# A change to a kernel

A Trainium2 kernel in raw Bass for eight cores. Each change is traced through the code before it is run; then its result is given, and at the end why.

## The inputs

From the reference program:

~~~python
D_MODEL = 1024
BATCH = 8
SEQ = 4096
DEPTH = 1
CHUNK = 64
D_MIX = D_MODEL
EPS = 1e-6
NEG_INF = -1e30
ATTN_WIDTH = D_MIX // 2
ATTN_HEAD_DIM = 64
ATTN_Q_HEADS = ATTN_WIDTH // ATTN_HEAD_DIM
ATTN_KV_HEADS = 2
ATTN_GROUP = ATTN_Q_HEADS // ATTN_KV_HEADS
WINDOW = 128
WINDOW_CHUNKS = WINDOW // CHUNK
ROPE_THETA = 10000.0
HGRN_WIDTH = D_MIX - ATTN_WIDTH
HGRN_EXPAND = 128
HGRN_HEADS = HGRN_WIDTH // HGRN_EXPAND
HGRN_KEY_DIM = HGRN_EXPAND
HGRN_VAL_DIM = HGRN_WIDTH // HGRN_HEADS
D_FF = 2816
FFN_RES_WEIGHT = 0.5
N_SUBLAYERS = 3
N_MOD = 3 * N_SUBLAYERS
PROJ_WIDTHS = (ATTN_WIDTH, ATTN_KV_HEADS * ATTN_HEAD_DIM, ATTN_KV_HEADS * ATTN_HEAD_DIM,
               HGRN_WIDTH, HGRN_WIDTH, HGRN_WIDTH, HGRN_WIDTH)
PROJ_OFFSETS = tuple(int(o) for o in np.cumsum(PROJ_WIDTHS)[:-1])
D_PROJ = int(sum(PROJ_WIDTHS))
kernel_name = "hybrid_swa_sink_hgrn2_macaron_block"
def setup_inputs(seed: int = 0) -> dict:
    key = jax.random.key(seed)
    ks = jax.random.split(key, 16)
    f32 = jnp.float32
    x = jax.random.normal(ks[0], (BATCH, SEQ, D_MODEL), f32)
    c = jax.random.normal(ks[1], (BATCH, D_MODEL), f32)
    offset = jax.random.randint(ks[2], (BATCH, 1), 0, 64, dtype=jnp.int32) * CHUNK
    positions = (offset + jnp.arange(SEQ, dtype=jnp.int32)[None, :]).astype(jnp.int32)
    w_cond = jax.random.normal(ks[3], (DEPTH, D_MODEL, N_MOD * D_MODEL), f32) * (0.5 * D_MODEL ** -0.5)
    b_cond = jax.random.normal(ks[4], (DEPTH, N_MOD * D_MODEL), f32) * 0.01
    norm_pre = 1.0 + 0.02 * jax.random.normal(ks[5], (DEPTH, N_SUBLAYERS, D_MODEL), f32)
    norm_post = 1.0 + 0.02 * jax.random.normal(ks[6], (DEPTH, N_SUBLAYERS, D_MODEL), f32)
    ffn_w_in = jax.random.normal(ks[7], (DEPTH, 2, D_MODEL, 2 * D_FF), f32) * (D_MODEL ** -0.5)
    ffn_w_out = jax.random.normal(ks[8], (DEPTH, 2, D_FF, D_MODEL), f32) * (D_FF ** -0.5)
    w_mix_in = jax.random.normal(ks[9], (DEPTH, D_MODEL, D_PROJ), f32) * (D_MODEL ** -0.5)
    w_mix_out = jax.random.normal(ks[10], (DEPTH, D_MIX, D_MODEL), f32) * (D_MIX ** -0.5)
    attn_sinks = jax.random.normal(ks[11], (DEPTH, ATTN_Q_HEADS), f32)
    hgrn_lb_logits = 1.0 + 0.1 * jax.random.normal(ks[12], (DEPTH + 1, HGRN_WIDTH), f32)
    hgrn_gnorm = 1.0 + 0.02 * jax.random.normal(ks[13], (DEPTH, HGRN_VAL_DIM), f32)
    return {"x": x, "c": c, "positions": positions, "w_cond": w_cond, "b_cond": b_cond,
            "norm_pre": norm_pre, "norm_post": norm_post, "ffn_w_in": ffn_w_in,
            "ffn_w_out": ffn_w_out, "w_mix_in": w_mix_in, "w_mix_out": w_mix_out,
            "attn_sinks": attn_sinks, "hgrn_lb_logits": hgrn_lb_logits, "hgrn_gnorm": hgrn_gnorm}
~~~

## The kernel

This version passes the check below. Parts that the changes do not touch are left out, as marked.

~~~python
import numpy as np
from contextlib import ExitStack
import ml_dtypes
import concourse.bass as bass
import concourse.mybir as mybir
from concourse.bass_utils import run_bass_kernel_spmd
F32 = mybir.dt.float32
BF16 = mybir.dt.bfloat16
I32 = mybir.dt.int32
AF = mybir.ActivationFunctionType
ALU = mybir.AluOpType
AX = mybir.AxisListType
S = 4096
D = 1024
DFF = 2816
NF = DFF // 128
TB = 512
# ... lines 18 to 23 left out
NCHUNK = 34
OUT_SPLIT = ((0, 2), (2, 6), (6, 10), (10, 14), (14, 18), (18, 22))
MG = dict(F=0, V=1, G=2, Y=3, Q=4, K=5, O0=6, O1=7)
MGW = dict(F=512, V=512, G=512, Y=512, Q=512, K=256, O0=512, O1=512)
# ... lines 28 to 30 left out
LAST = NJ - 1
# ... lines 32 to 40 left out
for _j in range(NJ):
    if NBK[_j] == 1:
        SEQ.append([(f, 0) for f in range(NF)])
    else:
        SEQ.append([(f, i) for i in range(2) for f in range(3)] + [(f, i) for f in range(3, NF) for i in range(2)])
# ... lines 46 to 49 left out
RI = {}
# ... lines 51 to 54 left out
        for _i in range(NBK[_j]):
            for _t in range(4):
                OI[_j, _n, _i, _t] = len(OI) + 1
    for _i in range(NBK[_j]):
        for _t in range(4):
            RI[_j, _i, _t] = len(RI) + 1
CI = {}
for _j in range(NJ):
    for _n, _i, _c in STEPS[_j]:
        if _i == NBK[_j] - 1 and _c < 5 and not (_j == LAST and _n == 1):
            CI[_j, _n, _c] = len(CI) + 1
NORMS = [("F", 0, 0), ("F", 0, 1), ("F", 1, 0), ("F", 1, 1), ("F", 2, 0)]
for _j in range(2, LAST):
    if next_mixer(_j) is not None:
        NORMS.append(("M", next_mixer(_j)))
    NORMS.append(("F", _j + 1, 0))
NQ = {key: q for q, key in enumerate(NORMS)}
MODS = [1, 0, 2, 4, 3, 5, 7, 6, 8]
MI = {v: i for i, v in enumerate(MODS)}
MOD_SUM = {}
MOD_PE = {}
MOD_FIN = {}
for _v, _sums, _pe, _fin in (
# ... lines 78 to 87 stand in the diff
    MOD_FIN[_fin] = _v
PE_AT = dict(qk=(0, 11), qkT=(3, 11), sc=(4, 11), pv=(6, 11), feat=(6, 11), k2T=(7, 11), st=(8, 11), rs=(9, 11), ro=(12, 11),
             cat=(48, 2), mo=(49, 2), F=(50, 2))
# ... lines 91 to 105 stand in the diff
        for _t in range(4):
            WHEN[_at, _name, _first + _dist * _t] = _t
RES_AT = {1: (0, 1, 3, 4), 2: (0, 1, 2, 3, 4, 5, 6, 7)}
def hev(q, dc):
    return dc + 1 if q == 0 else 4 + (q - 1) * 8 + dc + 1
def exi(tile, kb):
    return 2 * tile + kb
class Land:
    def __init__(self, h):
        self.h = h
        self.n = 0
    def next(self):
        self.n += 1
        return self.h, 16 * self.n
def build():
    nc = bass.Bass("TRN2", target_bir_lowering=False)
    def din(name, shape, dt=F32):
        return nc.dram_tensor(name, shape, dt, kind="ExternalInput").ap()
    x_d = din("x", [S, D])
    ccol_d = din("ccol", [128, 8])
    pos_d = din("pos", [128, NT], I32)
    wcond_d = din("w_cond", [9, 128, 8, D])
    bcol_d = din("b_col", [128, 9, 8])
    brow_d = din("b_row", [128, 3, D])
    npre_d = din("npre", [128, 3, 8])
    npost_d = din("npost", [128, 3, D])
    wf_d = din("w_ffn", [2, NCHUNK, 128, 2048])
    wm_d = din("w_mix", [8, 128, 4096])
    sinks_d = din("sinks", [128, 8])
# ... lines 135 to 140 left out
    out_d = nc.dram_tensor("out", [S, D], F32, kind="ExternalOutput").ap()
    x1_d = nc.dram_tensor("x1s", [S, D], F32).ap()
    x2_d = nc.dram_tensor("x2s", [S, D], F32).ap()
    rope_d = nc.dram_tensor("rope_s", [128, 2, NT * 32], F32).ap()
    wf_s = nc.dram_tensor("wf_s", [2, NCHUNK, 128, 2048], BF16).ap()
    wm_s = nc.dram_tensor("wm_s", [8, 128, 4096], BF16).ap()
    with ExitStack() as es:
        V, A, G_, P, SP = nc.vector, nc.scalar, nc.gpsimd, nc.tensor, nc.sync
# ... lines 149 to 155 left out
        s_cT, s_yo = sem("cat_transposed"), sem("mix_out")
# ... lines 157 to 159 left out
        s_yt, s_ee, s_xx, s_k2, s_sb = sem("y_tanh"), sem("exp_b"), sem("exp_minus_b"), sem("k2_moved"), sem("state_moved")
# ... lines 161 to 163 left out
        s_ff, s_gu, s_gs, s_scan = sem("forget"), sem("g_silu"), sem("g_scaled"), sem("log_cumsum")
        s_rope, s_den, s_cat = sem("rope"), sem("attn_den"), sem("attn_cat")
        s_q1, s_qt, s_dec, s_kt, s_x2, s_k2t = sem("q_silu"), sem("q_tilde"), sem("decay"), sem("k_tilde"), sem("x_decay"), sem("k2")
        s_st, s_scm, s_red, s_reps, s_cat2 = sem("state"), sem("scores_masked"), sem("rec_sumsq"), sem("rec_eps"), sem("rec_cat")
        s_ym, s_yeps, s_yres = sem("mix_scaled"), sem("mix_eps"), sem("mix_res")
# ... lines 169 to 172 left out
        d_wm, d_wf1 = sem("cast_wm"), sem("cast_wf1")
# ... lines 174 to 180 left out
        d_om = [Land(sem("om%d" % i)) for i in range(4)]
# ... lines 182 to 193 left out
        def at(name, shape, dt, off):
            n = 1
            for x in shape[1:]:
                n *= x
            n *= 2 if dt is BF16 else 4
            assert base + off + n <= limit, (name, base + off + n, limit)
            return nc.alloc_sbuf_tensor_at(name, shape, dt, offset=base + off)
        def take(name, shape, dt):
# ... lines 202 to 205 left out
            t = at(name, shape, dt, pos[0])
# ... lines 207 to 223 left out
        Gt = take("G", [128, 3, D], BF16)
        fw = [take("fw%d" % i, [128, 2048], BF16) for i in range(5)]
        act0 = take("act", [128, NF, TB], BF16)
        hF = take("hF", [128, 8, TB], BF16)
        xin = [take("xin%d" % i, [128, D], F32) for i in range(2)]
        xn = [take("xn%d" % i, [128, D], BF16) for i in range(4)]
        ob = [take("ob%d" % i, [128, D], F32) for i in range(4)]
        xre = [take("xre%d" % i, [128, D], F32) for i in range(2)]
# ... lines 232 to 234 left out
        R = pos[0]
# ... lines 236 to 240 left out
        lb = take("lnf", [128, 4, TB], F32)
        gs = take("gs", [128, 4, 512], BF16)
        gu = take("gu", [128, 512], F32)
        ta = take("ta", [128, TB], F32)
        ee = take("ee", [128, TB], F32)
        xx = take("xx", [128, TB], F32)
        qt = take("qt", [128, 2, TB], BF16)
        kt = take("kt", [128, TB], BF16)
        k2T = take("k2T", [128, TB], BF16)
        dec = take("dec", [128, 4, 8], F32)
        qkT = [take("qkT%d" % i, [128, 640], BF16) for i in range(3)]
        qkr = take("qkr", [128, 640], BF16)
        vbe = [take("vbe%d" % i, [128, 2, 65], BF16) for i in range(3)]
        PTs = take("PTs", [128, 2, 2, 512], BF16)
        cat_off = pos[0]
        cat = take("cat", [128, 4, D], BF16)
        catT = take("catT", [128, 8, 128], BF16)
        Sf = take("Sf", [128, 7, 128], F32)
        Sb = take("Sb", [128, 8, 128], BF16)
        carry = take("carry", [128, 4, 128], F32)
        k2 = take("k2c", [128, 4, 128], BF16)
        scm = [take("scm%d" % i, [128, 4, 128], BF16) for i in range(2)]
        cs = take("cs", [128, 2, 128], F32)
        dn = [take("dn%d" % i, [128, 2, 8], F32) for i in range(2)]
        ost = [take("ost%d" % i, [128, 8], F32) for i in range(2)]
# ... lines 266 to 273 stand in the diff
        fw.append(at("fw5", [128, 2048], BF16, R + 45056))
        acc = at("acc", [128, D], F32, R + 49152)
        brow = at("brow", [128, D], F32, R + 53248)
        npo = at("npo", [128, D], F32, R + 57344)
        rc = at("rc", [128, NT, 32], F32, R + 61440)
        act1 = at("act2", [128, NF, TB], BF16, R + 65536)
        ob2_off = R + 88064
        for i in range(4):
            ob.append(at("obb%d" % i, [128, D], F32, ob2_off + 4096 * i))
        ang, rr, kf, mk_ = (at(nm, [128, NT, 32], F32, ob2_off + 4096 * i) for i, nm in enumerate(("ang", "rr", "kf", "mk_")))
        tail = R + 104448
        posf = at("posf", [128, NT], F32, tail)
        posi = at("posi", [128, NT], I32, tail + 128)
        invf = at("invf", [128, 32], F32, tail + 256)
        ccol = at("ccol", [128, 8], F32, tail + 384)
        lbl = at("lbl", [128, 2, 4], F32, tail + 416)
        lbt = at("lbt", [128, 4], F32, tail + 448)
        fwe = [at("fwe%d" % i, [128, 2048], BF16, R + 4096 * i) for i in range(12)]
        hFs, acts = (hF, hF2), (act0, act1)
        MIX_END = MIX_LAG + NB
        FW = {}
        PREV = {}
        in_slot = {}
# ... lines 297 to 323 left out
        def released(j, c):
            if c < NF:
                return s_up, GI[j, c, NBK[j] - 1]
            n, ci = divmod(c - NF, 6)
            return (s_chunk, CI[j, n, ci]) if ci < 5 else (s_out, OI[j, n, NBK[j] - 1, 3])
        XIN = {}
# ... lines 330 to 335 left out
        XRE = {}
# ... lines 337 to 341 left out
        for n, key in enumerate(order):
# ... lines 343 to 346 left out
            if was is None:
                free = (s_xn, 8)
            elif was[0] == "O":
                free = (s_yres, was[1] * 4 + was[2] + 1)
            else:
                free = (s_ores, RI[was[1], was[2] // 4, was[2] % 4])
            XRE[key] = (xre[n % 2],) + d_xre[n % 2].next() + free
        OB = {}
        X1S = {}
        X2S = {}
# ... lines 357 to 367 left out
        for T in range(NT):
            X2S[T] = d_om[T % 4].next()
        MW = {}
# ... lines 371 to 378 left out
        def pe():
# ... lines 380 to 407 left out
            def gate(j, f, i, p):
                gi = GI[j, f, i]
                h = hFs[i]
                wt, land, value = FW[j, f]
                w3 = wt[:].rearrange("p (k c) -> p k c", c=256)
                P.wait_ge(land, value)
# ... lines 414 to 451 left out
            def out_chunk(j, n, i, ci, half):
                f0, f1 = OUT_SPLIT[ci]
                wt, land, value = FW[j, NF + n * 6 + ci]
                if half == 0:
                    P.wait_ge(land, value)
                    if n == 0:
                        P.wait_ge(s_act, GI[j, f1 - 1, i])
                for tt in (2 * half, 2 * half + 1):
                    if ci == 0:
                        out_free(j, n, i, tt)
                    for f in range(f0, f1):
                        mt = P.matmul(bank(tt), lhsT=acts[i][:, f, tt * 128:(tt + 1) * 128], rhs=wt[:, (f - f0) * 512:(f - f0 + 1) * 512],
                                      start=(f == 0), stop=(f == NF - 1))
# ... lines 465 to 468 left out
            def out_tile(j, tt):
                out_free(j, 1, 0, tt)
                for ci, (f0, f1) in enumerate(OUT_SPLIT):
                    wt, land, value = FW[j, NF + 6 + ci]
                    P.wait_ge(land, value)
                    for f in range(f0, f1):
                        mt = P.matmul(bank(tt), lhsT=acts[0][:, f, tt * 128:(tt + 1) * 128], rhs=wt[:, (f - f0) * 512:(f - f0 + 1) * 512],
                                      start=(f == 0), stop=(f == NF - 1))
                mt.then_inc(s_out, 1)
            def feat(b, m, name, c, done):
                wt, land, value = MW[m, name]
                P.wait_ge(land, value)
# ... lines 481 to 483 left out
            def tokn(b, m, name, tt, done):
                wt, land, value = MW[m, name]
                P.wait_ge(land, value)
# ... lines 487 to 489 left out
            def qk_proj(m, tt):
                wq, land, value = MW[m, "Q"]
                P.wait_ge(land, value)
                wk, land, value = MW[m, "K"]
                P.wait_ge(land, value)
# ... lines 495 to 499 left out
            def qk_T(T):
                P.wait_ge(s_rope, 6 * (T + 1))
# ... lines 502 to 533 left out
            def state_add(C):
# ... lines 535 to 538 left out
                for t in range(4):
                    for a in range(2):
                        mt = P.matmul(bank(X0 + a)[:, t * 128:(t + 1) * 128], lhsT=k2[a * 64:(a + 1) * 64, t, :],
# ... lines 542 to 563 left out
            def cat_T(T):
# ... lines 565 to 567 left out
                mt.then_inc(s_cT, 1)
            def mix_out(T):
                P.wait_ge(s_cc, T + 1)
                for n, name in enumerate(("O0", "O1")):
                    wt, land, value = MW[T // 4, name]
                    P.wait_ge(land, value)
# ... lines 574 to 721 left out
        def actp():
# ... lines 723 to 727 left out
            A.activation(out=ca[:], in_=ccol[:], func=AF.Tanh, scale=0.5).then_inc(s_misc_a, 1)
            def x_square(q, tt):
                t, land, value = XIN[q, tt]
                A.wait_ge(land, value)
# ... lines 732 to 734 left out
            def h_move(q, dcs, h, k):
                for dc in dcs:
# ... lines 737 to 739 left out
                    A.activation(out=h[:, dc, :], in_=bank16(b)[:, i * 512:(i + 1) * 512], func=AF.Identity,
                                 scale=a_col[:, k, dc:dc + 1], bias=sh_col[:, k, dc:dc + 1]).then_inc(s_hev, 1)
            def gate_tanh(j, f, i, p):
# ... lines 743 to 748 left out
                A.activation(out=tg[(gi - 1) % 2][:], in_=bank(2 * (p % 2)), func=AF.Tanh, scale=0.5).then_inc(s_tanh, 1)
            def out_square(j, n, i, tt):
                k = OI[j, n, i, tt]
                A.wait_ge(s_out, k)
                if k > 2:
                    A.wait_ge(s_osq, k - 2)
                A.activation(out=tg[k % 2][:], in_=bank(tt), func=AF.Square,
                             accum_out=est[(RI[j, i, tt] - 1) % 8][:, n:n + 1]).then_inc(s_osq, 1)
            def before(j, h):
                m, mn = mixer_of(j), next_mixer(j)
                if m is not None:
                    T0 = 4 * m
                    if h in (0, 2):
                        g_tanh(T0 + 2 + h // 2)
                    t = WHEN.get(("act", "sq", h))
                    if t is not None:
                        T = T0 + t
                        A.wait_ge(s_oo, T + 1)
                        A.wait_ge(s_gs, T0 + 4)
                        if T:
                            A.wait_ge(s_red, T)
                        A.activation(out=osq[:], in_=bank(Y1), func=AF.Square).then_inc(s_sq, 1)
                    t = WHEN.get(("act", "vb", h))
                    if t is not None:
                        T = T0 + t
# ... lines 774 to 790 stand in the diff
                        for kb in ((0, 1) if T else (1,)):
                            A.wait_ge(s_sc, exi(T, kb))
                            parts = ((0, 128, 0, 64), (64, 128, 64, 128)) if kb == 0 else ((0, 64, 0, 64), (0, 128, 64, 128))
                            b = X0 if kb == 0 else Y0
                            for p0, p1, q0, q1 in parts:
                                mt = A.activation(out=PTs[p0:p1, :, kb, :].rearrange("p g (j t) -> p g j t", t=128)[:, :, :, q0:q1],
                                                  in_=bank(b, 2)[p0:p1].rearrange("p (g j t) -> p g j t", g=2, t=128)[:, :, :, q0:q1],
                                                  func=AF.Exp, scale=0.125, bias=negc[p0:p1, 0:1])
                            mt.then_inc(s_ex, 1)
                    t = WHEN.get(("act", "yt", h))
                    if t is not None:
                        T = T0 + t
                        A.wait_ge(s_py, T + 1)
                        if T:
                            A.wait_ge(s_qt, T)
                        A.activation(out=ta[:], in_=bank(Y0), func=AF.Tanh, scale=0.5).then_inc(s_yt, 1)
                    t = WHEN.get(("act", "k2", h))
                    if t is not None:
                        A.wait_ge(s_kT, T0 + t + 1)
                        A.activation(out=k2[:], in_=bank16(Y1)[:, 0:512].rearrange("p (t d) -> p t d", d=128), func=AF.Copy).then_inc(s_k2, 1)
                    t = WHEN.get(("act", "sb0", h))
                    if t is not None:
                        T = T0 + t
# ... lines 814 to 818 left out
                    t = WHEN.get(("act", "sb", h))
# ... lines 820 to 823 left out
                    if t is not None:
                        A.wait_ge(s_cT, T0 + t + 1)
# ... lines 826 to 833 left out
                if mn is not None:
                    t = WHEN.get(("act", "ft", h))
                    if t is not None:
                        C = 4 * mn + t
                        A.wait_ge(s_pf, C + 1)
                        if t:
                            A.wait_ge(s_ff, C)
                        elif C:
                            A.wait_ge(s_qt, C)
                        A.activation(out=ta[:], in_=bank(Y0), func=AF.Tanh, scale=0.5).then_inc(s_ft, 1)
                    t = WHEN.get(("act", "xsq", h))
                    if t is not None:
                        x_square(NQ["M", mn], t)
                kind, d0, d1 = ACT_H.get(h, (None, 0, 0))
                if kind == "M" and mn is not None:
                    h_move(NQ["M", mn], range(d0, d1), hM, 1)
                elif kind == "F" and j < LAST:
                    h_move(NQ["F", j + 1, 0], range(d0, d1), hF, 0 if JOBS[j + 1][0] == 0 else 2)
                if h in FSQ and j < LAST:
                    x_square(NQ["F", j + 1, 0], FSQ[h])
                if j < LAST and NBK[j + 1] == 2 and h in (60, 62, 64, 66):
                    x_square(NQ["F", j + 1, 1], (h - 60) // 2)
                if mn is not None:
                    if h in ACT_V:
                        tt = ACT_V[h]
                        A.wait_ge(s_pv, 4 * mn + tt + 1)
                        A.activation(out=vt[:, tt, :], in_=bank((Y1, Y0, X0, X1)[tt]), func=AF.Copy).then_inc(s_vc, 1)
# ... lines 861 to 868 stand in the diff
                    if h in ACT_G:
                        g_tanh(4 * mn + ACT_G[h])
            def g_tanh(n):
                tt = n % 4
                A.wait_ge(s_pg, n + 1)
                if tt:
                    A.wait_ge(s_gs, n)
                elif n:
                    A.wait_ge(s_red, n)
                A.activation(out=gu[:], in_=bank((Y1, Y0)[tt % 2]), func=AF.Tanh, scale=0.5).then_inc(s_gt, 1)
            def setup(j, f):
                if j == 0 and f == 7:
                    A.wait_ge(s_mc, 2)
                    A.activation(out=lbt[:], in_=lbt[:], func=AF.Tanh, scale=0.5).then_inc(s_misc_a, 1)
                    A.wait_ge(s_mc, 3)
                    A.activation(out=esink[:], in_=esink[:], func=AF.Exp).then_inc(s_misc_a, 1)
                if j == 0 and f == 9:
                    A.wait_ge(s_rt, 18)
                    A.activation(out=kf[:], in_=rc[:], func=AF.Sin).then_inc(s_misc_a, 1)
                    A.activation(out=ang[:], in_=rr[:], func=AF.Sin).then_inc(s_misc_a, 1)
            for tt in range(4):
                x_square(0, tt)
            A.wait_ge(s_modc, 2)
# ... lines 892 to 915 left out
        def dve():
# ... lines 917 to 923 left out
            def x_eps(q, tt):
# ... lines 925 to 927 left out
                V.tensor_scalar(out=t[:, 1:2], in0=t[:, 0:1], scalar1=D * EPS, scalar2=None, op0=ALU.add).then_inc(s_xeps, 1)
# ... lines 929 to 983 left out
            def out_scale(j, n, i, tt):
# ... lines 985 to 990 left out
                if n == 1:
                    e = est[(RI[j, i, tt] - 1) % 8]
                    V.tensor_scalar(out=e[:, 2:3], in0=e[:, 0:1], scalar1=e[:, 1:2], scalar2=D * EPS, op0=ALU.add, op1=ALU.add).then_inc(s_oeps, 1)
            def out_res(j, i, tt):
                o = OB[j, i, tt][0]
                e = est[(RI[j, i, tt] - 1) % 8]
                x, land, value, _, _ = XRE["R", j, 4 * i + tt]
                V.wait_ge(s_opw, RI[j, i, tt])
                V.wait_ge(land, value)
# ... lines 1000 to 1005 left out
            def scan(C):
                c = C % 4
                V.wait_ge(s_ln, C // 4 + 1)
                V.tensor_tensor_scan(out=lb[:, c, :], data0=rmask[:], data1=lb[:, c, :], initial=0.0, op0=ALU.mult, op1=ALU.add).then_inc(s_scan, 1)
            def rope(T):
                m, tt = divmod(T, 4)
                V.wait_ge(CS[m][0], CS[m][1])
                V.wait_ge(s_vb, T + 1)
                if T:
                    V.wait_ge(s_qt, T)
                cb = cs[:, 0, tt * 32:(tt + 1) * 32].unsqueeze(1).broadcast_to([128, 10, 32])
                sb = cs[:, 1, tt * 32:(tt + 1) * 32].unsqueeze(1).broadcast_to([128, 10, 32])
                qk3 = bank(X0, 2)[:, 0:640].rearrange("p (h d) -> p h d", d=64)
                o3 = qkr[:].rearrange("p (h d) -> p h d", d=64)
                n = 6 * T
                V.tensor_tensor(out=ra, in0=qk3[:, :, 0:32], in1=cb, op=ALU.mult).then_inc(s_rope, 1)
                V.tensor_tensor(out=rb, in0=qk3[:, :, 32:64], in1=sb, op=ALU.mult).then_inc(s_rope, 1)
                V.wait_ge(s_rope, n + 2)
                V.tensor_tensor(out=o3[:, :, 0:32], in0=ra, in1=rb, op=ALU.subtract).then_inc(s_rope, 1)
                V.wait_ge(s_rope, n + 3)
                V.tensor_tensor(out=ra, in0=qk3[:, :, 32:64], in1=cb, op=ALU.mult).then_inc(s_rope, 1)
                V.tensor_tensor(out=rb, in0=qk3[:, :, 0:32], in1=sb, op=ALU.mult).then_inc(s_rope, 1)
                V.wait_ge(s_rope, n + 5)
                V.tensor_tensor(out=o3[:, :, 32:64], in0=ra, in1=rb, op=ALU.add).then_inc(s_rope, 1)
            def attn_norm(T):
# ... lines 1031 to 1038 stand in the diff
                                in1=esink[:].rearrange("p (b h) -> p b h", h=4), op=ALU.add).then_inc(s_den, 1)
                V.wait_ge(s_den, 2 * T + 1)
                V.reciprocal(out=d[:, 1, :], in_=d[:, 0, :]).then_inc(s_den, 1)
                V.wait_ge(s_den, 2 * T + 2)
                V.tensor_tensor(out=cat[:, tt, 0:512].rearrange("p (b h d) -> p b h d", h=4, d=64), in0=o4[:, :, :, 0:64],
                                in1=d[:, 1, :].rearrange("p (b h) -> p b h", h=4).unsqueeze(3).broadcast_to([128, 2, 4, 64]),
                                op=ALU.mult).then_inc(s_cat, 1)
            def q_tilde(C):
                V.wait_ge(s_yt, C + 1)
                V.scalar_tensor_tensor(out=ta[:], in0=ta[:], scalar=1.0, in1=bank(Y0), op0=ALU.add, op1=ALU.mult).then_inc(s_q1, 1)
                V.wait_ge(s_ee, C + 1)
                V.wait_ge(s_q1, C + 1)
                V.scalar_tensor_tensor(out=qt[:, C % 2, :], in0=ta[:], scalar=-QSC, in1=ee[:], op0=ALU.mult, op1=ALU.mult).then_inc(s_qt, 1)
            def decay(C):
                c = C % 4
                V.wait_ge(s_ee, C + 1)
                V.tensor_copy(out=dec[:, c, :], in_=ee[:].rearrange("p (n t) -> p n t", t=64)[:, :, 63]).then_inc(s_dec, 1)
                V.wait_ge(s_xx, C + 1)
                V.scalar_tensor_tensor(out=kt[:], in0=ff[:, c, :], scalar=1.0, in1=xx[:], op0=ALU.subtract, op1=ALU.mult).then_inc(s_kt, 1)
            def k2_make(C):
                c = C % 4
                V.wait_ge(s_kt, C + 1)
                V.tensor_tensor(out=xx[:].rearrange("p (n t) -> p n t", t=64), in0=xx[:].rearrange("p (n t) -> p n t", t=64),
                                in1=dec[:, c, :].unsqueeze(2).broadcast_to([128, 8, 64]), op=ALU.mult).then_inc(s_x2, 1)
                V.wait_ge(s_x2, C + 1)
                V.scalar_tensor_tensor(out=k2T[:], in0=ff[:, c, :], scalar=1.0, in1=xx[:], op0=ALU.subtract, op1=ALU.mult).then_inc(s_k2t, 1)
            def state(C):
# ... lines 1066 to 1068 left out
                    V.wait_ge(s_sb, 2 * C)
                else:
                    V.wait_ge(s_zero, 1)
                for n in range(8):
                    src = carry[:, c, :] if n == 0 else Sf[:, n - 1, :]
                    dst = carry[:, c, :] if n == 7 else Sf[:, n, :]
                    if n:
                        V.wait_ge(s_st, 8 * C + n)
                    if n == 7:
                        V.wait_ge(s_sb, 2 * C + 1)
                    V.scalar_tensor_tensor(out=dst, in0=src, scalar=dec[:, c, n:n + 1],
                                           in1=bank(X0 + n % 2)[:, (n // 2) * 128:(n // 2 + 1) * 128],
                                           op0=ALU.mult, op1=ALU.add).then_inc(s_st, 1)
            def mask(C):
                V.wait_ge(s_rs, C + 1)
                V.tensor_tensor(out=scm[C % 2][:], in0=bank(Y0).rearrange("p (t q) -> p t q", q=128),
                                in1=hmask[:].unsqueeze(1).broadcast_to([128, 4, 128]), op=ALU.mult).then_inc(s_scm, 1)
            def rec_sum(C):
                o = ost[C % 2]
                V.wait_ge(s_sq, C + 1)
                V.tensor_reduce(out=o[:, 0:4], in_=osq[:].rearrange("p (t e) -> p t e", e=128), axis=AX.X, op=ALU.add).then_inc(s_red, 1)
                V.wait_ge(s_red, C + 1)
                V.tensor_scalar(out=o[:, 4:8], in0=o[:, 0:4], scalar1=128 * EPS, scalar2=None, op0=ALU.add).then_inc(s_reps, 1)
# ... lines 1092 to 1097 stand in the diff
                                           op0=ALU.mult, op1=ALU.mult).then_inc(s_cat2, 1)
            def mix_scale(T):
                V.wait_ge(s_ysq, T + 1)
                V.tensor_tensor(out=om[T % 4], in0=bank(X0, 2), in1=Gt[:, 1, :], op=ALU.mult).then_inc(s_ym, 1)
                e = yst(T)
                V.tensor_scalar(out=e[:, 2:3], in0=e[:, 0:1], scalar1=D * EPS, scalar2=None, op0=ALU.add).then_inc(s_yeps, 1)
            def mix_res(T):
                x, land, value, _, _ = XRE["O", T // 4, T % 4]
                V.wait_ge(s_ypw, T + 1)
                V.wait_ge(land, value)
                V.wait_ge(s_ym, T + 1)
                V.scalar_tensor_tensor(out=om[T % 4], in0=om[T % 4], scalar=yst(T)[:, 2:3], in1=x[:], op0=ALU.mult, op1=ALU.add).then_inc(s_yres, 1)
            def forget(C):
                c = C % 4
                V.wait_ge(s_ft, C + 1)
                if C >= 4:
                    V.wait_ge(s_k2t, C - 3)
                V.tensor_scalar(out=ff[:, c, :], in0=ta[:], scalar1=c01[:, 1, c:c + 1], scalar2=c01[:, 0, c:c + 1],
                                op0=ALU.mult, op1=ALU.add).then_inc(s_ff, 1)
            def g_gate(n):
                tt = n % 4
                V.wait_ge(s_gt, n + 1)
                V.scalar_tensor_tensor(out=gu[:], in0=gu[:], scalar=1.0, in1=bank((Y1, Y0)[tt % 2]), op0=ALU.add, op1=ALU.mult).then_inc(s_gu, 1)
                V.wait_ge(s_gu, n + 1)
                if n >= 4 and tt == 0:
                    V.wait_ge(s_cat2, 4 * n)
                V.tensor_tensor(out=gs[:, tt, :].rearrange("p (c e) -> p c e", e=128), in0=gu[:].rearrange("p (c e) -> p c e", e=128),
                                in1=gnb[:].unsqueeze(1).broadcast_to([128, 4, 128]), op=ALU.mult).then_inc(s_gs, 1)
            def rope_tables(part):
# ... lines 1127 to 1163 left out
            def before(j, h):
                m, mn = mixer_of(j), next_mixer(j)
                if m is not None:
# ... lines 1167 to 1169 left out
                    if h == 0:
                        scan(T0)
                    t = WHEN.get(("dve", "rsum", h))
                    if t is not None:
                        rec_sum(T0 + t)
                    t = WHEN.get(("dve", "rcat", h))
                    if t is not None:
                        rec_cat(T0 + t)
                    t = WHEN.get(("dve", "rope", h))
                    if t is not None:
                        rope(T0 + t)
                    t = WHEN.get(("dve", "dec", h))
                    if t is not None:
                        decay(T0 + t)
                    t = WHEN.get(("dve", "k2", h))
                    if t is not None:
                        k2_make(T0 + t)
                    t = WHEN.get(("dve", "an", h))
                    if t is not None:
                        attn_norm(T0 + t)
                    t = WHEN.get(("dve", "qtl", h))
                    if t is not None:
                        q_tilde(T0 + t)
                    t = WHEN.get(("dve", "state", h))
                    if t is not None:
                        state(T0 + t)
                    t = WHEN.get(("dve", "mask", h))
                    if t is not None:
                        mask(T0 + t)
                    t = WHEN.get(("dve", "scan", h))
                    if t is not None and t < 3:
                        scan(T0 + t + 1)
# ... lines 1202 to 1231 left out
            def residuals(j, f):
                if j and f in RES_AT[NBK[j - 1]]:
                    k = RES_AT[NBK[j - 1]].index(f)
# ... lines 1235 to 1244 left out
            def mods(j, ph, s):
                if (j, ph, s) in MOD_SUM:
                    v, q = MOD_SUM[j, ph, s]
                    t, land, value = mod_land[v, q]
                    V.wait_ge(land, value)
# ... lines 1250 to 1329 left out
        def pool():
            def x_root(q, tt):
                n = 4 * q + tt
                G_.wait_ge(s_xeps, n + 1)
                t = st[n % 8][:, 1:2]
                G_.tensor_tensor(out=t, in0=t, in1=mhalf[:, 0:1], op=ALU.pow).then_inc(s_xpw, 1)
            def out_root(j, i, tt):
                n = RI[j, i, tt]
                G_.wait_ge(s_oeps, n)
                t = est[(n - 1) % 8][:, 2:3]
                G_.tensor_tensor(out=t, in0=t, in1=mhalf[:, 0:1], op=ALU.pow).then_inc(s_opw, 1)
            def rec_root(C):
                G_.wait_ge(s_reps, C + 1)
                t = ost[C % 2][:, 4:8]
                G_.tensor_tensor(out=t, in0=t, in1=mhalf[:, 0:4], op=ALU.pow).then_inc(s_rpw, 1)
            def mix_root(T):
                G_.wait_ge(s_yeps, T + 1)
                t = yst(T)[:, 2:3]
                G_.tensor_tensor(out=t, in0=t, in1=mhalf[:, 0:1], op=ALU.pow).then_inc(s_ypw, 1)
            def cast(c):
                t, land, _ = FW[0, c]
                if c < 6:
                    k = (5, 5, 6, 6, 7, 7)[c]
                    G_.wait_ge(d_stg[k].h, 16)
                    if c == 5:
                        G_.wait_ge(s_acc, 16)
                else:
                    free, value = released(0, c - 6)
                    G_.wait_ge(free, value)
                    G_.wait_ge(WB[c - 6][0], WB[c - 6][1])
                G_.dma_start(out=t[:, 0:width(c)], in_=wf_d[0, c, :, 0:width(c)]).then_inc(land, 16)
            def roots(j, h):
                m, mn = mixer_of(j), next_mixer(j)
                t = WHEN.get(("dve", "rsum", h))
                if m is not None and t is not None:
                    rec_root(4 * m + t)
                t = WHEN.get(("dve", "ms", h))
                if m is not None and t is not None:
                    mix_root(4 * m + t)
                t = WHEN.get(("dve", "xeps", h))
                if mn is not None and t is not None:
                    x_root(NQ["M", mn], t)
                if j < LAST:
                    if h - 1 in FSQ:
                        x_root(NQ["F", j + 1, 0], FSQ[h - 1])
                    if NBK[j + 1] == 2 and h in (60, 62, 64):
                        x_root(NQ["F", j + 1, 1], (h - 60) // 2)
            G_.wait_ge(s_setup, 2)
            for tt in range(4):
                x_root(0, tt)
            for c in range(6):
# ... lines 1381 to 1387 stand in the diff
                    if NBK[j] == 2 and j and p == 0:
                        x_root(NQ["F", j, 1], 3)
                    if i != NBK[j] - 1:
                        continue
                    roots(j, 2 * f)
                    roots(j, 2 * f + 1)
                    if j == 0 and f + 6 < NCHUNK:
# ... lines 1395 to 1404 stand in the diff
                        G_.wait_ge(OB[1, 1, s_][1], OB[1, 1, s_][2])
                    for t in vbe:
                        G_.memset(t[:], 1.0)
                    G_.memset(carry[:], 0.0)
                    G_.memset(PTs[:], 0.0).then_inc(s_zero, 1)
                for s, (nn, i, ci) in enumerate(STEPS[j]):
                    if NBK[j] == 1:
                        roots(j, 44 + 2 * s)
                        roots(j, 45 + 2 * s)
                    else:
                        roots(j, 44 + s)
                    if j == LAST and nn == 1:
                        out_root(j, 0, ci)
# ... lines 1418 to 1423 stand in the diff
                    G_.wait_ge(s_out, OI[1, 1, 0, 0])
                    G_.dma_start(out=wm_s[7], in_=wm_d[7]).then_inc(d_wm, 16)
        def sp():
            def load_x(q, tt):
                kind, blk = NORMS[q][0], None
                t, land, _ = XIN[q, tt]
                if kind == "M":
                    tile, src = NORMS[q][1] * 4 + tt, x1_d
                    SP.wait_ge(X1S[tile][0], X1S[tile][1])
                else:
                    fi, blks = JOBS[NORMS[q][1]]
                    tile, src = blks[NORMS[q][2]] * 4 + tt, (x_d, x2_d)[fi]
                    if fi:
                        SP.wait_ge(X2S[tile][0], X2S[tile][1])
                if q == 1:
                    SP.wait_ge(s_xn, tt + 1)
                elif q:
                    SP.wait_ge(s_xn, 4 + tt + 1 if q == 2 and tt < 2 else 4 * q + tt - 1)
                SP.dma_start(out=t[:], in_=src[tile * 128:(tile + 1) * 128, :]).then_inc(land, 16)
            def load_res(j, r):
                tile = JOBS[j][1][r // 4] * 4 + r % 4
                t, land, _, free, value = XRE["R", j, r]
                SP.wait_ge(free, value)
                SP.dma_start(out=t[:], in_=src_of(j)[0][tile * 128:(tile + 1) * 128, :]).then_inc(land, 16)
            def load_mres(m, tt):
                tile = 4 * m + tt
                t, land, _, free, value = XRE["O", m, tt]
                SP.wait_ge(free, value)
# ... lines 1452 to 1457 left out
            def store_mres(T):
                SP.wait_ge(s_yres, T + 1)
                SP.dma_start(out=x2_d[T * 128:(T + 1) * 128, :], in_=om[T % 4]).then_inc(X2S[T][0], 16)
            def load_w(j, c):
# ... lines 1462 to 1465 left out
                if was is not None:
                    free, value = released(was[0], was[1])
                    SP.wait_ge(free, value)
# ... lines 1469 to 1475 left out
                if (j, c) == (6, 0):
                    SP.wait_ge(d_wf1, 16 * 17)
                SP.dma_start(out=t[:, 0:width(c)], in_=wf_s[JOBS[j][0], c, :, 0:width(c)]).then_inc(land, 16)
# ... lines 1479 to 1525 left out
            for j in range(NJ):
                m, mn = mixer_of(j), next_mixer(j)
                for p, (f, i) in enumerate(SEQ[j]):
# ... lines 1529 to 1536 left out
                    if j == 0:
                        SP.wait_ge(FW[0, f][1], FW[0, f][2])
                        SP.dma_start(out=wf_s[0, f], in_=FW[0, f][0][:]).then_inc(WB[f][0], 16)
# ... lines 1540 to 1548 left out
                    if j:
                        ats = RES_AT[NBK[j - 1]]
# ... lines 1551 to 1569 left out
                for s, (n, i, ci) in enumerate(STEPS[j]):
                    k = s // NBK[j]
                    if s and not (j == LAST and n == 1):
                        n_, i_, ci_ = STEPS[j][s - 1]
                        was = (j, NF + 6 * n_ + ci_)
                    else:
                        i_, was = NBK[j] - 1, (j, NF - 1)
                    if i_ == NBK[j] - 1 and was in FOLLOWS and FOLLOWS[was][0] and not (j == LAST and n == 1):
                        load_w(*FOLLOWS[was])
                    if j == 0 and i == 0:
                        c = NF + 6 * n + ci
                        SP.wait_ge(FW[0, c][1], FW[0, c][2])
                        SP.dma_start(out=wf_s[0, c, :, 0:width(c)], in_=FW[0, c][0][:, 0:width(c)]).then_inc(WB[c][0], 16)
# ... lines 1583 to 1595 left out
                    if mn is not None:
# ... lines 1597 to 1605 left out
                        elif k == 10:
                            if mn == 0:
                                SP.wait_ge(d_ropest, 32)
                            else:
                                SP.wait_ge(s_rope, 6 * 4 * mn)
# ... lines 1611 to 1620 left out
            for tt in range(4):
                o, land, value, _ = OB[LAST, 0, tt]
# ... lines 1623 to 1640 left out
def _consts():
# ... lines 1642 to 1650 left out
    return dict(ident=ident, hmask=hm.astype(bf), rmask=rmask.astype(bf), invf=invf)
# ... lines 1652 to 1654 left out
def make_in_maps(x, c, positions, w_cond, b_cond, norm_pre, norm_post, ffn_w_in, ffn_w_out,
# ... lines 1656 to 1659 left out
    for fi in range(2):
        win = np.asarray(ffn_w_in[0, fi], f)
        wout = np.asarray(ffn_w_out[0, fi], f)
        for i in range(NF):
# ... lines 1664 to 1673 left out
    cols = dict(F=np.arange(1280, 1792), V=np.arange(1792, 2304), G=np.arange(2304, 2816), Y=np.arange(768, 1280), Q=qcols,
                K=np.arange(512, 768))
# ... lines 1676 to 1680 left out
    bc = np.asarray(b_cond[0], f).reshape(9, D)
    shared = dict(
        w_cond=np.ascontiguousarray(np.asarray(w_cond[0], f).reshape(8, 128, 9, D).transpose(2, 1, 0, 3)),
        b_col=np.ascontiguousarray(bc.reshape(9, 8, 128).transpose(2, 0, 1)),
        b_row=np.ascontiguousarray(np.broadcast_to(bc[[2, 5, 8]][None], (128, 3, D))),
        npre=np.ascontiguousarray(np.asarray(norm_pre[0], f).reshape(3, 8, 128).transpose(2, 0, 1)),
        npost=np.ascontiguousarray(np.broadcast_to(np.asarray(norm_post[0], f)[None], (128, 3, D))),
# ... lines 1688 to 1693 left out
    for b in range(8):
        m = dict(shared)
# ... lines 1696 to 1705 left out
~~~

## The check

Each version is built for the chip and then run in the instruction-level simulator with its race detector on. The run must end, and the outputs must be finite and agree with the reference within bounds. A version can fail by a data race, a semaphore race, a deadlock, NaN or inf, wrong values, a read of memory that it has not written, or a refusal by the build. The simulator fills memory that was never written with NaN and refuses most reads of bytes that still belong to an earlier tile.

## Change 1, to the kernel above

~~~diff
--- before.py
+++ after.py
@@ -78,10 +78,10 @@
         (2, [(0, "g", 8), (0, "g", 9), (0, "g", 10), (0, "g", 11)], (0, "g", 12), (0, "g", 13)),
         (4, [(0, "g", 16), (0, "g", 18), (0, "g", 20), (0, "o", 2)], (0, "o", 8), (0, "o", 9)),
         (3, [(0, "o", 12), (0, "o", 14), (0, "o", 16), (0, "o", 18)], (0, "o", 20), (0, "o", 21)),
-        (5, [(1, "g", 2), (1, "g", 3), (1, "g", 4), (1, "g", 5)], (1, "g", 6), (1, "g", 7)),
-        (7, [(1, "g", 8), (1, "g", 9), (1, "g", 10), (1, "g", 11)], (1, "g", 12), (1, "g", 13)),
-        (6, [(1, "g", 14), (1, "g", 15), (1, "g", 16), (1, "g", 17)], (1, "g", 18), (1, "g", 19)),
-        (8, [(1, "o", 2), (1, "o", 4), (1, "o", 6), (1, "o", 8)], (1, "o", 10), (1, "o", 11))):
+        (5, [(1, "g", 4), (1, "g", 6), (1, "g", 8), (1, "g", 10)], (1, "g", 11), (1, "g", 12)),
+        (7, [(1, "g", 13), (1, "g", 15), (1, "g", 17), (1, "g", 19)], (1, "g", 20), (1, "g", 21)),
+        (6, [(1, "o", 0), (1, "o", 3), (1, "o", 6), (1, "o", 9)], (1, "o", 10), (1, "o", 11)),
+        (8, [(1, "o", 12), (1, "o", 15), (1, "o", 18), (1, "o", 21)], (1, "o", 22), (1, "o", 23))):
     for _q, _at in enumerate(_sums):
         MOD_SUM[_at] = (_v, _q)
     MOD_PE[_pe] = _v
@@ -91,15 +91,16 @@
 PE_NORM = {44: ("M", (0, 1)), 45: ("M", (2,)), 46: ("M", (3,)), 57: ("F", (0,)), 58: ("F", (1,)), 59: ("F", (2, 3))}
 PE_V = {60: 0, 61: 1, 62: 2, 63: 3}
 PE_G = {64: 0, 65: 1, 67: 2}
-ACT_AT = dict(vb=(1, 11), qc=(4, 11), ee=(4, 11), ex=(5, 11), yt=(7, 11), k2=(8, 11), sb0=(8, 11), sb=(11, 11), sq=(13, 11),
+ACT_AT = dict(vb=(1, 11), qc=(4, 11), ee=(3, 11), ex=(5, 11), yt=(7, 11), k2=(8, 11), sb0=(8, 11), sb=(11, 11), sq=(13, 11),
               xsq=(5, 9), cc=(49, 2), ysq=(50, 2), ft=(51, 2))
 ACT_H = {45: ("M", 0, 4), 47: ("M", 4, 8), 58: ("F", 0, 2), 59: ("F", 2, 4), 60: ("F", 4, 8)}
 ACT_V = {61: 0, 62: 1, 63: 2, 64: 3}
 ACT_G = {65: 0, 66: 1}
-DVE_AT = dict(rope=(1, 11), an=(7, 11), qtl=(8, 11), dec=(5, 11), k2=(6, 11), state=(9, 11), scan=(10, 11), mask=(10, 11), rsum=(14, 11), rcat=(15, 11),
+DVE_AT = dict(rope=(1, 11), an=(7, 11), qtl=(8, 11), dec=(5, 11), k2=(6, 11), state=(9, 11), scan=(10, 11), mask=(10, 11), rsum=(13, 11), rcat=(14, 11),
               xeps=(6, 9), xn=(7, 9), forget=(52, 2), ms=(51, 2), mr=(53, 2))
 DVE_G = {66: 0, 67: 1}
 FSQ = {47: 0, 48: 1, 53: 2, 54: 3}
+CASTS = {2: (14, 24, 29), 3: (4, 11, 18, 25, 30), 4: (4, 11, 18, 25, 30), 5: (4, 11, 18, 25)}
 WHEN = {}
 for _at, _tab in (("pe", PE_AT), ("act", ACT_AT), ("dve", DVE_AT)):
     for _name, (_first, _dist) in _tab.items():
@@ -266,8 +267,8 @@
         ra = ee[:, 0:320].rearrange("p (h d) -> p h d", d=32)
         rb = xx[:, 0:320].rearrange("p (h d) -> p h d", d=32)
         osq = gu
-        om = [lb[:, 2 * i:2 * i + 2, :].rearrange("p a t -> p (a t)") for i in range(2)]
-        om += [at("om%d" % i, [128, D], F32, cat_off + 4096 * i)[:] for i in range(2)]
+        om = [at("om0", [128, D], F32, cat_off)[:], lb[:, 0:2, :].rearrange("p a t -> p (a t)"),
+              lb[:, 2:4, :].rearrange("p a t -> p (a t)"), at("om3", [128, D], F32, cat_off + 4096)[:]]
         stg_off = (24576, 32768, 40960, 0, 8192, 16384, 65536, 73728)
         stg = [at("stg%d" % i, [128, 2, D], F32, R + o) for i, o in enumerate(stg_off)]
         hF2 = at("hF2", [128, 8, TB], BF16, R + 36864)
@@ -774,17 +775,18 @@
                         A.wait_ge(s_qk, T + 1)
                         A.activation(out=vbe[T % 3][:, :, 0:64], in_=bank(X1)[:, 128:256].rearrange("p (g d) -> p g d", d=64),
                                      func=AF.Copy).then_inc(s_vb, 1)
+                    t = WHEN.get(("act", "ee", h))
+                    if t is not None:
+                        T = T0 + t
+                        A.wait_ge(s_rope, 6 * T + 6)
+                        A.wait_ge(s_scan, T + 1)
+                        A.activation(out=ee[:], in_=lb[:, t, :], func=AF.Exp).then_inc(s_ee, 1)
+                        A.activation(out=xx[:], in_=lb[:, t, :], func=AF.Exp, scale=-1.0).then_inc(s_xx, 1)
                     t = WHEN.get(("act", "qc", h))
                     if t is not None:
                         T = T0 + t
                         A.wait_ge(s_qT, T + 1)
                         A.activation(out=qkT[T % 3][:], in_=bank16(X0)[:, 0:640], func=AF.Copy).then_inc(s_qc, 1)
-                    t = WHEN.get(("act", "ee", h))
-                    if t is not None:
-                        T = T0 + t
-                        A.wait_ge(s_scan, T + 1)
-                        A.activation(out=ee[:], in_=lb[:, t, :], func=AF.Exp).then_inc(s_ee, 1)
-                        A.activation(out=xx[:], in_=lb[:, t, :], func=AF.Exp, scale=-1.0).then_inc(s_xx, 1)
                     t = WHEN.get(("act", "ex", h))
                     if t is not None:
                         T = T0 + t
@@ -861,8 +863,8 @@
                     if h == 62:
                         A.wait_ge(s_ff, 4 * mn + 4)
                         if m is not None:
-                            A.wait_ge(X2S[4 * m][0], X2S[4 * m][1])
                             A.wait_ge(X2S[4 * m + 1][0], X2S[4 * m + 1][1])
+                            A.wait_ge(X2S[4 * m + 2][0], X2S[4 * m + 2][1])
                         for c in range(4):
                             mt = A.activation(out=lb[:, c, :], in_=ff[:, c, :], func=AF.Ln)
                         mt.then_inc(s_ln, 1)
@@ -1031,8 +1033,7 @@
                 tt = T % 4
                 d = dn[T % 2]
                 if T >= 4 and tt == 0:
-                    V.wait_ge(X2S[T - 2][0], X2S[T - 2][1])
-                    V.wait_ge(X2S[T - 1][0], X2S[T - 1][1])
+                    V.wait_ge(X2S[T - 4][0], X2S[T - 4][1])
                 V.wait_ge(s_at, T + 1)
                 o4 = bank(X0, 2).rearrange("p (b c) -> p b c", c=512)[:, :, 0:260].rearrange("p b (h e) -> p b h e", e=65)
                 V.tensor_tensor(out=d[:, 0, :].rearrange("p (b h) -> p b h", h=4), in0=o4[:, :, :, 64],
@@ -1092,6 +1093,8 @@
             def rec_cat(C):
                 c = C % 4
                 V.wait_ge(s_rpw, C + 1)
+                if C >= 4 and c == 0:
+                    V.wait_ge(X2S[C - 1][0], X2S[C - 1][1])
                 for t in range(4):
                     V.scalar_tensor_tensor(out=cat[:, t, 512 + c * 128:512 + (c + 1) * 128], in0=bank(Y1)[:, t * 128:(t + 1) * 128],
                                            scalar=ost[C % 2][:, 4 + t:5 + t], in1=gs[:, t, c * 128:(c + 1) * 128],
@@ -1381,7 +1384,10 @@
                 cast(c)
             for tt in range(4):
                 x_root(1, tt)
-            n = 0
+            n = [0]
+            def cast_second():
+                G_.dma_start(out=wf_s[1, 2 * n[0]:2 * n[0] + 2], in_=wf_d[1, 2 * n[0]:2 * n[0] + 2]).then_inc(d_wf1, 16)
+                n[0] += 1
             for j in range(NJ):
                 m, mn = mixer_of(j), next_mixer(j)
                 for p, (f, i) in enumerate(SEQ[j]):
@@ -1395,10 +1401,9 @@
                         cast(f + 6)
                     if j == 1 and f % 3 == 2:
                         G_.dma_start(out=wm_s[f // 3], in_=wm_d[f // 3]).then_inc(d_wm, 16)
-                    if 2 <= j <= 5 and f % 4 == 2 and f < 20 and n < 17:
+                    if f in CASTS.get(j, ()):
                         G_.wait_ge(s_gate, GI[j, f, 0])
-                        G_.dma_start(out=wf_s[1, 2 * n:2 * n + 2], in_=wf_d[1, 2 * n:2 * n + 2]).then_inc(d_wf1, 16)
-                        n += 1
+                        cast_second()
                 if j == 2:
                     G_.wait_ge(s_up, GI[2, NF - 1, 0])
                     for s_ in (0, 1, 2, 3):
@@ -1418,6 +1423,10 @@
                     elif ci == 5 and nn == 1:
                         for tt in range(4):
                             out_root(j, i, tt)
+                    if NF + s in CASTS.get(j, ()):
+                        free, value = released(j, NF + s)
+                        G_.wait_ge(free, value)
+                        cast_second()
                     if j == 0 and i == 1 and NF + 6 * nn + ci + 6 < NCHUNK:
                         cast(NF + 6 * nn + ci + 6)
                 if j == 1:
~~~

### Trace

1. Hunks in order.
   - Mods 5, 7, 6, 8 move later in job 1, the last finishing at `(1, "o", 23)`.
   - `ee` goes from half 4 to 3, `rsum` from 14 to 13, `rcat` from 15 to 14. `CASTS` is new.
   - `om[0]` now lies on `cat_off`, `om[1]` on `lb[:, 0:2]`, `om[2]` on `lb[:, 2:4]`, `om[3]` on `cat_off + 4096`.
   - The exp pair is placed ahead of `qc` and gains `A.wait_ge(s_rope, 6 * T + 6)`.
   - Before the Ln, the waits become `X2S[4m+1]` and `X2S[4m+2]`.
   - `attn_norm` waits only for `X2S[T - 4]`; `rec_cat` waits for `X2S[C - 1]` when c is 0.
   - The Pool's second weight cast runs through `cast_second` at the `CASTS` places, some in the output phase.

2. Mods: do the places exist? Job 1 has two blocks, so twelve chunks give 24 steps, 0 to 23, and (1, "o", 23) is the last. Gate places up to 21 exist, as NF is 22. How the mod loads share staging buffers is in lines left out, so nothing is concluded about that.

3. Exp at half 3. `ee` and `xx` hold `ra` and `rb` during rope. Rope(T) runs on VectorE at half 1 + 11t and increments `s_rope` six times, so `A.wait_ge(s_rope, 6 * T + 6)` covers the last read of `ra` and `rb`. Are the earlier readers of `ee` done? q_tilde(T-1) is covered by rope's own `V.wait_ge(s_qt, T)`. decay(T-1) and k2_make(T-1) read these buffers, and rope(T) follows them on VectorE; its wait on `s_qt` comes after q_tilde at half 8, later than both (halves 5 and 6). scan(T) is issued at half 10 of the preceding tile, or at half 0 for t = 0, before half 3. Neither VectorE wait depends on the ScalarE `qc`. No cycle shows here.

4. `rsum` and `rcat`, t = 0: PE `ro` at 12, ScalarE `sq` at 13, VectorE `rsum` at 13, Pool root at 13, `rcat` at 14. For t = 3: 45, 46, 46, 47, and cat_T(0) is at 48. Each link has its semaphore (`s_oo`, `s_sq`, `s_reps`, `s_rpw`). Moving a consumer one half earlier leaves every producer at a lower or equal half.

5. Cast counts: 3 + 5 + 5 + 4 = 17 calls, two chunks each, 34 = NCHUNK. `SP.wait_ge(d_wf1, 16 * 17)` is therefore reached. The output places 24, 29, 25, 30 map to s = 2, 7, 3, 8; ci = 2, 1, 3, 2, all below 5, so `CI` has the keys. The last call is at job 5, s = 3. Exactly where SP loads (6, 0) depends on `FOLLOWS`, which is left out.

6. The new homes of `om`, forward direction (store finished before reuse).
   - `cat` is [128, 4, 1024] bf16, 2048 bytes per tile: tile 0 at 0, 1 at 2048, 2 at 4096, 3 at 6144. `om[0]` takes 4096 bytes, tiles 0 and 1; `om[3]` takes tiles 2 and 3.
   - attn_norm(T) with tt = 0 first writes tile 0 at half 7 after `X2S[T - 4]`, the store of `om[0]`; tile 1 follows at half 18.
   - rec_cat(c = 0) at half 14 writes all four tiles after `X2S[C - 1]`, the store of `om[3]`; attn_norm for tile 2 comes at half 29, later on VectorE.
   - Ln overwrites all of `lb` after the stores of `om[1]` and `om[2]`. These three waits match the three homes.

7. The reverse direction: is `cat` finished with before `om[0]` is written? `PE_AT` gives cat=(48,2), mo=(49,2). PE order is cat_T(0) at 48, mix_out(0) at 49, cat_T(1) at 50, mix_out(1) at 51, cat_T(2) at 52, mix_out(2) at 53, cat_T(3) at 54. cat_T(1) reads tile 1, bytes 2048 to 4095.
   mix_scale(0) comes at VectorE half 51: `V.wait_ge(s_ysq, T + 1)`, then `V.tensor_tensor(out=om[T % 4], in0=bank(X0, 2), in1=Gt[:, 1, :], op=ALU.mult)`. It writes bytes 0 to 4095 of `cat`, tile 1 included.

8. Does the chain to `s_ysq` = 1 include cat_T(1)? The square is on ScalarE at half 50 and squares the output of mix_out(0), done before cat_T(1) on PE. The ScalarE copy that waits for cat_T, `A.wait_ge(s_cT, T0 + t + 1)`, is at 49 for t = 0 and at 51 for t = 1; the t = 1 copy, the one waiting for cat_T(1), comes after the square. The forget projections and `forget` start at halves 50 to 52, and on VectorE `forget` is after half 51. So no printed wait puts cat_T(1) before mix_scale(0). The body of the square is left out, but waiting for its own mix_out gives no such edge. The Trainium skill's overview states that engines run in parallel and synchronize only through semaphores.

9. Was this covered in the former layout? There tile 0 and 1 bytes were `om[2]`, written by mix_scale(2) after mix_out(2) at PE 53, after cat_T(1) at 50. `om[3]`, on tiles 2 and 3, is written after mix_out(3) at 55, after cat_T(3) at 54; that half is unchanged. The former `om[0]` was on `lb`, free by then. Now `om[1]` and `om[2]` on `lb` are written after the last exp at half 36, earlier on ScalarE than the squares, so those close. Only `om[0]` lost its order.

10. Consequence: from the first mixer job, a VectorE write of cat tile 1 and a PE read of it are unordered. cat_T(1) may be delayed by its own waits, so values could also be spoiled, but the race detector sees the missing order on any schedule. The remaining doubts are left-out lines (the square's waits, mod staging). The forecast is a data race between mix_scale(0) on `om[0]` and cat_T(1).

Verdict before the run: it fails with a data race (chance of passing: 13 in 100).

### Result

The version failed with a data race.

~~~text
RaceCondition: Single-core race (core 0)
WRITE(om0_134) without proper synchronization with prior op READ(cat_121) which is PE instruction #3773, but this WRITE is only synchronized with PE instructions through #3760.
Prior Instruction I-4857 :  PE Matmult out=[dt.bfloat16@psum_all_set+7680:[[8192, 128], [1, 128]]] in=[dt.bfloat16@ident_43_set:[[128, 128], [1, 128]], dt.bfloat16@cat_121_set+1536:[[4096, 128], [1, 128]]] start_tensor_calc=True stop_tensor_calc=True is_transpose=True tile_size=(128, 128) tile_position=(0, 0) 
Current Instruction I-21787 : DVE TensorTensor out=[dt.float32@om0_134_set:[[1024, 128], [1, 1024]]] in=[dt.float32@psum_all_set+2048:[[4096, 128], [1, 1024]], dt.bfloat16@G_58_set+1024:[[3072, 128], [1, 1024]]] op=AluOpType.mult  update:S[mix_scaled]++1
~~~

## Trying a fix

Steps 7 to 9 found this fault. WRITE(om0_134) is mix_scale(0); READ(cat_121) at element 1536, inside tile 1, is a transpose of cat_T(1), PE #3773. VectorE is ordered only through PE #3760. The write has to wait for cat_T(1): `s_cT` at T + 2.

~~~diff
--- before.py
+++ after.py
@@ -1102,4 +1102,6 @@
             def mix_scale(T):
                 V.wait_ge(s_ysq, T + 1)
+                if T % 4 == 0:
+                    V.wait_ge(s_cT, T + 2)
                 V.tensor_tensor(out=om[T % 4], in0=bank(X0, 2), in1=Gt[:, 1, :], op=ALU.mult).then_inc(s_ym, 1)
                 e = yst(T)
~~~

`s_cT` rises once per `cat_T`, so T + 2 covers both tiles under `om[0]`; `om[3]` is already covered by mix_out(3). The wait should not close a cycle: cat_T(1) is issued at PE half 50, before mix_out(1), which likely needs mix_scale(0). The highest count is 30 of 32. The remaining risk is a fault that this one hid, above all left-out waits that rest on the former homes of `om`, such as those for late weight slots or the stores. Chance of passing: 77 in 100.

The patched version passed the check.

The pass confirms that the added `s_cT` wait orders this pair and closes no cycle in the simulator; the patched version was not run on a chip. The patch cures the fault and keeps every hunk of the change. It gives up only the freedom of `mix_scale` to start on `om[0]` before `cat_T(T + 1)` has ended. `om[3]` needs no such wait. The pass covers the hunks together, so none is proven alone.

## Why change 1 failed

The deciding rule is from the code and the Trainium skill's overview: engines are ordered only by semaphores, so a wait that leads back to `mix_out(0)` says nothing of a transpose that PE issues later. Before the change these bytes were `om[2]`, written after `mix_out(2)`, which PE completes after `cat_T(1)`.

A chip is exposed too: a late transpose would take bytes of the scaled mix output in place of tile 1. No chip run is shown, so how often is not known.

The trace in hindsight. The forecast before the run was right, and steps 7 and 8 decided it. Recounted, the halves, the 17 casts and the tile bytes hold. Step 8 rested partly on the square's left-out body; the message settles that its waits give no edge to `cat_T(1)`. Mod staging (step 2) and the place of the job 6 load (step 5) rest on left-out lines; the patched version keeps those lines and passes the check.

To carry over. When buffers that share space with another tensor are permuted, check both directions for each new home: the store that must finish before the tensor is rewritten, and the last reader of every byte covered, including tiles of a later trip.
